# Mixer projections reordered: values first, row statistics deferred into them, every projection pair sharing its S4·R22 product

A Trainium2 kernel in Tile, reviewed for correctness before it was run.

## The reference

~~~python
import jax, jax.numpy as jnp
from jax import lax
import numpy as np
D_MODEL = 1024
BATCH = 1
SEQ = 1024
DEPTH = 1
CHUNK = 64
RET_HEADS = 4
RET_QK_DIM = 256
RET_V_DIM = 256
RET_QK = RET_HEADS * RET_QK_DIM
RET_V = RET_HEADS * RET_V_DIM
POOL_WINDOWS = (2, 4, 8, 16)
POOL_GROUPS = 4
POOL_GROUP_DIM = 256
POOL_WIDTH = POOL_GROUPS * POOL_GROUP_DIM
N_BRANCH = 2
IN_WIDTH = 2 * RET_QK + 2 * RET_V + POOL_WIDTH + N_BRANCH * D_MODEL
D_FF = 2816
ROPE_BASE = 10000.0
NORM_EPS = 1e-6
FFN_RES_WEIGHT = 0.5
kernel_name = "hybrid_retention_pool_macaron"
def rmsnorm(x, g):
    xf = x.astype(jnp.float32)
    y = xf * lax.rsqrt(jnp.mean(xf * xf, axis=-1, keepdims=True) + NORM_EPS)
    return (y * g.astype(jnp.float32)).astype(x.dtype)
def swiglu_ffn(x, w_in, w_out):
    gate, up = jnp.split(x @ w_in, 2, axis=-1)
    return (jax.nn.silu(gate) * up) @ w_out
def rotary(x):
    s, d = x.shape[1], x.shape[-1]
    half = d // 2
    inv_freq = ROPE_BASE ** (-jnp.arange(half, dtype=jnp.float32) / half)
    ang = jnp.arange(s, dtype=jnp.float32)[:, None] * inv_freq[None, :]
    cos = jnp.cos(ang)[None, :, None, :].astype(x.dtype)
    sin = jnp.sin(ang)[None, :, None, :].astype(x.dtype)
    x1, x2 = x[..., :half], x[..., half:]
    return jnp.concatenate([x1 * cos - x2 * sin, x1 * sin + x2 * cos], axis=-1)
def retention(q, k, v):
    b, s, h, dk = q.shape
    dv = v.shape[-1]
    nc = s // CHUNK
    log_gamma = jnp.log(1.0 - 2.0 ** (-5.0 - jnp.arange(h, dtype=jnp.float32)))
    idx = jnp.arange(CHUNK, dtype=jnp.float32)
    inner_decay = jnp.exp(log_gamma[:, None, None] * jnp.abs(idx[:, None] - idx[None, :]))
    q_decay = jnp.exp(log_gamma[None, :] * (idx[:, None] + 1.0))
    k_decay = jnp.exp(log_gamma[None, :] * (CHUNK - 1.0 - idx[:, None]))
    chunk_decay = jnp.exp(log_gamma * CHUNK)
    qc = q.reshape(b, nc, CHUNK, h, dk)
    kc = k.reshape(b, nc, CHUNK, h, dk)
    vc = v.reshape(b, nc, CHUNK, h, dv)
    scores = jnp.einsum("bnchd,bnshd->bnhcs", qc, kc) * inner_decay[None, None]
    inner = jnp.einsum("bnhcs,bnshe->bnche", scores, vc)
    def step(state, inp):
        q_i, k_i, v_i = inp
        cross = jnp.einsum("bchd,bhde->bche", q_i * q_decay[None, :, :, None], state)
        new_state = state * chunk_decay[None, :, None, None] + jnp.einsum(
            "bchd,bche->bhde", k_i * k_decay[None, :, :, None], v_i)
        return new_state, cross
    state0 = jnp.zeros((b, h, dk, dv), jnp.float32)
    xs = (qc.transpose(1, 0, 2, 3, 4), kc.transpose(1, 0, 2, 3, 4), vc.transpose(1, 0, 2, 3, 4))
    _, cross = lax.scan(step, state0, xs)
    out = inner + cross.transpose(1, 0, 2, 3, 4)
    return out.reshape(b, s, h, dv)
def multiscale_pool(p, w_group, scale):
    b, s, _ = p.shape
    pf = p.astype(jnp.float32).reshape(b, s, POOL_GROUPS, POOL_GROUP_DIM)
    cs = jnp.concatenate([jnp.zeros((b, 1, POOL_GROUPS, POOL_GROUP_DIM), jnp.float32),
                          jnp.cumsum(pf, axis=1)], axis=1)
    t = jnp.arange(s, dtype=jnp.float32)
    outs = []
    for g, w in enumerate(POOL_WINDOWS):
        cs_g = cs[:, :, g]
        shifted = jnp.pad(cs_g[:, : s + 1 - w], ((0, 0), (w - 1, 0), (0, 0)))
        count = jnp.minimum(t + 1.0, float(w))[None, :, None]
        outs.append((cs_g[:, 1:] - shifted) / count - pf[:, :, g])
    pooled = jnp.stack(outs, axis=2)
    mixed = jnp.einsum("bsgc,gcd->bsgd", pooled, w_group.astype(jnp.float32))
    return (mixed.reshape(b, s, POOL_WIDTH) * scale.astype(jnp.float32)).astype(p.dtype)
def setup_inputs(seed: int = 0) -> dict:
    key = jax.random.key(seed)
    ks = jax.random.split(key, 20)
    f32 = jnp.float32
    def nrm(k, shape, fan_in):
        return jax.random.normal(k, shape, f32) * (fan_in ** -0.5)
    def gain(k, shape):
        return 1.0 + 0.02 * jax.random.normal(k, shape, f32)
    return {
        "x": jax.random.normal(ks[0], (BATCH, SEQ, D_MODEL), f32),
        "norm_ffn1": gain(ks[1], (DEPTH, D_MODEL)),
        "ffn1_w_in": nrm(ks[2], (DEPTH, D_MODEL, 2 * D_FF), D_MODEL),
        "ffn1_w_out": nrm(ks[3], (DEPTH, D_FF, D_MODEL), D_FF),
        "norm_mix": gain(ks[4], (DEPTH, D_MODEL)),
        "w_in": nrm(ks[5], (DEPTH, D_MODEL, IN_WIDTH), D_MODEL),
        "gate_bias": 0.02 * jax.random.normal(ks[6], (DEPTH, N_BRANCH, D_MODEL), f32),
        "pool_w": nrm(ks[7], (DEPTH, POOL_GROUPS, POOL_GROUP_DIM, POOL_GROUP_DIM), POOL_GROUP_DIM),
        "pool_scale": gain(ks[8], (DEPTH, POOL_WIDTH)),
        "w_ret_up": nrm(ks[9], (DEPTH, RET_V, D_MODEL), RET_V),
        "w_pool_up": nrm(ks[10], (DEPTH, POOL_WIDTH, D_MODEL), POOL_WIDTH),
        "w_out": nrm(ks[11], (DEPTH, D_MODEL, D_MODEL), D_MODEL),
        "norm_ffn2": gain(ks[12], (DEPTH, D_MODEL)),
        "ffn2_w_in": nrm(ks[13], (DEPTH, D_MODEL, 2 * D_FF), D_MODEL),
        "ffn2_w_out": nrm(ks[14], (DEPTH, D_FF, D_MODEL), D_FF),
        "norm_final": gain(ks[15], (D_MODEL,)),
    }
def reference(x, norm_ffn1, ffn1_w_in, ffn1_w_out, norm_mix, w_in, gate_bias, pool_w,
              pool_scale, w_ret_up, w_pool_up, w_out, norm_ffn2, ffn2_w_in, ffn2_w_out,
              norm_final):
    b, s, _ = x.shape
    split_points = [RET_QK, 2 * RET_QK, 2 * RET_QK + RET_V, 2 * RET_QK + 2 * RET_V,
                    2 * RET_QK + 2 * RET_V + POOL_WIDTH]
    h = x
    for l in range(DEPTH):
        h = h + FFN_RES_WEIGHT * swiglu_ffn(rmsnorm(h, norm_ffn1[l]), ffn1_w_in[l], ffn1_w_out[l])
        u = rmsnorm(h, norm_mix[l])
        proj = u @ w_in[l]
        q, k, v, g_ret, p, gates = jnp.split(proj, split_points, axis=-1)
        q = rotary(q.reshape(b, s, RET_HEADS, RET_QK_DIM))
        k = rotary(k.reshape(b, s, RET_HEADS, RET_QK_DIM)) * (RET_QK_DIM ** -0.5)
        v = v.reshape(b, s, RET_HEADS, RET_V_DIM)
        ret = retention(q.astype(jnp.float32), k.astype(jnp.float32), v.astype(jnp.float32))
        ret = ret * lax.rsqrt(jnp.mean(ret * ret, axis=-1, keepdims=True) + NORM_EPS)
        ret = ret.reshape(b, s, RET_V).astype(proj.dtype) * jax.nn.silu(g_ret)
        pool_out = multiscale_pool(p, pool_w[l], pool_scale[l])
        gate = jax.nn.sigmoid(gates.reshape(b, s, N_BRANCH, D_MODEL) + gate_bias[l])
        merged = gate[:, :, 0] * (ret @ w_ret_up[l]) + gate[:, :, 1] * (pool_out @ w_pool_up[l])
        h = h + merged @ w_out[l]
        h = h + FFN_RES_WEIGHT * swiglu_ffn(rmsnorm(h, norm_ffn2[l]), ffn2_w_in[l], ffn2_w_out[l])
    return rmsnorm(h, norm_final)
_drawn_inputs = setup_inputs
def setup_inputs(seed=0):
    import zlib
    import numpy as np
    out = dict(_drawn_inputs(seed))
    spreads = {}
    factors = {'norm_ffn1': 5.562,
     'norm_mix': 3.919,
     'gate_bias': 8.0,
     'pool_scale': 20.9,
     'norm_ffn2': 21.38,
     'norm_final': 8.187}
    for name, (base, spread) in spreads.items():
        noise = np.random.default_rng([zlib.crc32(name.encode()), seed]).standard_normal(out[name].shape)
        drawn = base * np.exp(spread * noise) if base else spread * noise
        out[name] = __import__('jax').numpy.asarray(drawn.astype(out[name].dtype))
    for name, factor in factors.items():
        out[name] = (out[name] * factor).astype(out[name].dtype)
    return out
~~~

## The kernel before

This version passed the check below.

Parts that the change does not touch are left out, as marked.

~~~python
from collections import deque
from contextlib import ExitStack, contextmanager
from itertools import chain
import numpy as np
import concourse.bass as bass
from concourse import mybir
from concourse._compat import with_exitstack
F32 = mybir.dt.float32
F32R = mybir.dt.float32r
BF16 = mybir.dt.bfloat16
AF = mybir.ActivationFunctionType
ALU = mybir.AluOpType
ADD, SUB, MUL = ALU.add, ALU.subtract, ALU.mult
P = 128
S = 1024
D = 1024
KT = D // P
H = S // 2
DFF = 2816
FT = DFF // P
FH = FT // 2
NH = 4
HD = 256
CHUNK = 64
EPS = 1e-6
V_FFN1, V_MIX, V_FFN2, V_FINAL, V_SCALE, V_B0, V_B1, V_ONE = (i * KT for i in range(8))
NV = 8 * KT
C_ID, C_ONE, C_CNT, C_KDEC, C_QDEC = 0, P, 2 * P, 2 * P + 64, 2 * P + 72
NC = 2 * P + 80
SPAN = 2 * P
LOG_DECAY = np.log(1.0 - 2.0 ** (-5.0 - np.arange(NH, dtype=np.float64)))
N_PS, N_SUM, N_IDLE = 6, 2, 6
LINE, APART = 64, 22
N_MV, N_T4, N_RAW, N_WT, N_TL, N_C2 = 28, 9, 4, 5, 4, 8
LOOK = 4
BY_OPERAND = (0, 4, 1, 3, 2, 6, 5)
class Flow:
# ... lines 38 to 54 left out
    def until(self, ready):
        while not ready():
            self.back.popleft()()
    def add(self, *work):
        self.back.extend(work)
@with_exitstack
def block_kernel(ctx: ExitStack, tc, x, x_tok, vecs, f1_in, f1_out, w_in, w_v, pool_w, w_ret, w_pool, w_o,
# ... lines 62 to 70 left out
    cp = ctx.enter_context(tc.tile_pool(name="cp", bufs=1))
    sb = ctx.enter_context(tc.tile_pool(name="sb", bufs=1))
    ps = ctx.enter_context(tc.tile_pool(name="ps", bufs=N_PS, space=bass.MemoryType.PSUM))
    dr = ctx.enter_context(tc.tile_pool(name="dr", bufs=1, space=bass.MemoryType.DRAM))
    def mv(name):
        return sb.tile([P, 2, H], F32R, tag="mv", bufs=N_MV, name=name)
    def wt(name, at=0):
        w = sb.tile([P, S + LINE], F32R, tag="wt", bufs=N_WT, name=name)
        return w[:, at : at + S].rearrange("p (z i c) -> p z i c", z=2, i=4)
    def raw(name):
        return sb.tile([P, S], F32, tag="raw", bufs=N_RAW, name=name)
    def tl(name):
        return sb.tile([P, S], F32, tag="tl", bufs=N_TL, name=name)
    def t4(name):
        return sb.tile([P, S], F32, tag="t4", bufs=N_T4, name=name)
    def c2(name):
        return sb.tile([P, H], F32, tag="c2", bufs=N_C2, name=name)
    def bank(name):
        return ps.tile([P, H], F32, tag="ps", name=name)
    def sum_bank(name):
        return ps.tile([P, H], F32, tag="sum", bufs=N_SUM, name=name)
    def load(dst, src):
        nc.sync.dma_start(dst, src)
    def eights(name):
        return sb.tile([P, 32], F32, tag="ss", bufs=2, name=name)[:, :8]
    def spill(name, n, width=S):
        return [dr.tile([P, width], F32, tag=f"{name}{i}", name=f"{name}{i}") for i in range(n)]
    def half(t, j):
        return t[:, j * H : (j + 1) * H]
    LO, HI = slice(0, HD), slice(HD, H)
# ... lines 101 to 125 left out
    vec = cp.tile([P, NV], F32, name="vec")
    neg = cp.tile([P, NV], F32, name="neg")
    cst = cp.tile([P, NC], F32, name="cst")
    load(vec, vecs)
    warm = cp.tile([P, 1], F32, name="warm")
# ... lines 131 to 133 left out
    cp.tile([P, 8], F32, name="line")
    zero = sb.tile([P, 2 * H], BF16, tag="c2", bufs=N_C2, name="zero")[:, :H]
# ... lines 136 to 141 left out
    ones_r = cp.tile([P, P], F32R, name="ones_r")
    def inverse_root(sums, n, name):
        m = sums.shape[-1]
        def st(k):
            return sb.tile([P, 8], F32, tag="st", bufs=10, name=f"{name}{k}")[:, :m]
# ... lines 147 to 152 left out
        r = sb.tile([P, 8], F32, tag="rt", bufs=3, name=f"{name}r")[:, :m]
# ... lines 154 to 161 left out
    def spread(r, name):
        n = r.shape[-1]
        b = bank(f"{name}b")[:, : n * P]
        r2 = sb.tile([P, 2, 8], F32R, tag="r2", bufs=1, name=f"{name}r2")
        split(r2[:, 0, :n], r2[:, 1, :n], r)
        for z in range(2):
            dg = sb.tile([P, H], F32R, tag="c2", bufs=N_C2, name=f"{name}dg{z}")[:, : n * P]
# ... lines 169 to 190 left out
    class Next(Norm):
        def __init__(self, name, gain, keep=None):
            super().__init__(name)
            self.gain, self.keep = gain, keep
# ... lines 195 to 208 left out
        def g(self, mt, v=None):
            if self.gain is None:
                return None
            v = vec if v is None else v
            return v[:, self.gain + mt : self.gain + mt + 1]
        def r11(self, i):
# ... lines 215 to 217 left out
        def r22(self, i):
            if self.gain is None:
                return
            R22 = self.tiles[i + 4, 1]
            act(R22, R22, AF.Copy, scale=self.g(i + 4))
        def less(self, dst, a, b, i):
            if self.gain is None:
                tt(dst, a, b, SUB)
            else:
                stt(dst, b, self.g(i, neg), a, MUL, ADD)
        def t2(self, i):
            R11, R12, R22 = self.tiles[i, 0], self.tiles[i, 1], self.tiles[i + 4, 1]
            t1 = self.t1s[i] = c2(f"{self.name}t1{i}")
            tt(t1, R12, R11, SUB)
            self.less(R11, R22, t1, i)
            self.put("T2", i, R11)
        def t1(self, i):
            self.put("T1", i, self.t1s.pop(i), self.g(i))
        def t3(self, i):
            R12, R22 = self.tiles[i, 1], self.tiles[i + 4, 1]
            self.less(R12, R22, R12, i)
            self.put("T3", i, R12)
        def r21(self, i):
            self.put("R21", i, self.tiles[i + 4, 0], self.g(i + 4))
        def p22(self, i):
            self.put("R22", i, self.tiles[i + 4, 1])
        def t4_(self, i):
            R21, T2 = self.tiles[i + 4, 0], self.tiles[i, 0]
            if self.gain is None:
                tt(R21, R21, T2, SUB)
            else:
                stt(R21, R21, self.g(i + 4), T2, MUL, SUB)
            self.put("T4", i, R21)
        def blocks(self, R, tags, over=False):
            left, x = dict(zip(("y3", "y2", "y4") if over else ("y1", "y3", "y2", "y4"), tags)), {}
            def sums(z):
                for i in range(2):
                    m = self.M[R, 2 * i + z]
                    v = c2(f"{self.name}x{i}{z}")
                    tt(v, m[:, 0].bitcast(F32), m[:, 1].bitcast(F32), ADD)
                    x.update({(i, j, z): half_of(v, j) for j in range(2)})
            def difference(n, z):
# ... lines 260 to 262 left out
                tt(to, p, q, SUB)
                if n not in left:
                    m, at = self.M[R, z], HI
                else:
                    tag, bufs = left[n]
                    if (R, n) not in self.made:
                        self.made[R, n] = sb.tile([P, 2, H], F32R, tag=tag, bufs=bufs, name=f"{self.name}{R}{n}")
# ... lines 270 to 272 left out
                if z and n == "y4":
                    self.ready.add(R)
            work = []
            for z in range(2):
                work.append(lambda z=z: (sums(z), difference("y1", z)))
                work.append(lambda z=z: difference("y3", z))
                work.append(lambda z=z: (difference("y2", z), difference("y4", z)))
            return work
        def block(self, R, n, z):
            if isinstance(n, str):
                flow.until(lambda: R in self.ready)
                return self.Y[R, n, z]
            return parts(self.operand(R, 2 * n[0] + z), (LO, HI)[n[1]])
        def work(self, *steps):
            for f in steps:
                for i in range(4):
                    flow.add(lambda f=f, i=i: f(i))
        def stats(self, sums=None, between=()):
            def roots():
                t = sums if sums is not None else token_sums(self.ssq, range(8), self.name)
                self.r_tok = inverse_root(t, D, self.name)
            def rows():
                rb = t4(f"{self.name}rb")
                for q in range(2):
                    copy(half(rb, q), spread(self.r_tok[:, 4 * q : 4 * q + 4], f"{self.name}{q}"))
                self.rb = rb
            flow.add(roots, *between, rows)
        def operand(self, n, i):
            flow.until(lambda: (n, i) in self.M)
            return self.M[n, i]
        def rms(self):
            flow.until(lambda: self.rb is not None)
            return self.rb
    class Group(list):
        pass
    def strassen(nx, wa, wb, name, evac, end, begin=None, shared=(), dest=None):
        t = {}
        def blocks():
            ra, rb = raw(f"{name}ra"), raw(f"{name}rb")
            load(ra, wa)
            load(rb, wb)
            t.update(L11=half(ra, 0), L12=half(ra, 1), L21=half(rb, 0), L22=half(rb, 1))
        def combine(n, a, b, op):
            t[n] = c2(f"{name}{n}")
            tt(t[n], t[a], t[b], op)
        def prep_w(n):
            def go():
                if n == "L11":
                    blocks()
                elif n in ("S2", "S3") and "S1" not in t:
                    combine("S1", "L21", "L22", ADD)
                if n == "S2":
                    combine("S2", "S1", "L11", SUB)
                elif n == "S3":
                    t["S3"] = t["L21"]
                    tt(t["S3"], t["L11"], t["L21"], SUB)
                if n == "S4" or 3 in shared and n == "S1":
                    t["S4"] = t["S2"]
                    tt(t["S4"], t["L12"], t["S2"], SUB)
                t["w", n] = weights(t[n], f"{name}w{n}")
            return go
# ... lines 334 to 336 left out
        def u(n):
            t[n] = c2(f"{name}{n}")
            return t[n]
        def b1():
            if begin:
                begin()
            t["a"] = bank(f"{name}a")
            prod("a", "L11", "R11", True, False)
            t["b"] = sum_bank(f"{name}b")
            with soon():
                copy(t["b"], t["a"])
        def b6():
            prod("b", "S2", "T2", False, False)
            with soon():
                copy(u("v"), t["b"])
        def fourth():
            if "b5" in t and "p7" in t:
                with soon():
                    evac((1, 1), t["b"], t["p7"])
        def b5():
            prod("b", "S1", "T1", False, False)
            t["b5"] = True
            fourth()
        def b7():
            t["e"] = bank(f"{name}e")
            prod("e", "S3", "T3", True, False)
            with soon():
                copy(u("p7"), t["e"])
            fourth()
        def b2():
            prod("a", "L12", "R21", False, True)
            with soon():
                evac((0, 0), t["a"], None)
        def b3():
            prod("b", "S4", "R22", False, True)
            with soon():
                evac((0, 1), t["b"], None)
        def b4():
            prod("e", "L22", "T4", False, True)
            with soon():
                evac((1, 0), t["e"], t["v"])
        def last(f):
# ... lines 379 to 383 left out
            return go
        g = Group([(prep_w("L11"), b1), (prep_w("S2"), b6), (prep_w("S1"), b5), (prep_w("S3"), b7),
                   (prep_w("L12"), b2), (prep_w("S4"), last(b3)), (prep_w("L22"), last(b4))])
        g.t, g.name, g.dest = t, name, dest
        g.finish = {3: last(lambda: evac((0, 1), t["b"], dest((0, 1)))), 2: lambda: evac((0, 0), t["a"], dest((0, 0)))}
        return g
    def common(nx, A, B, n):
        src, to, which, R = ("L12", "a", (0, 0), "R21") if n == 2 else ("S4", "b", (0, 1), "R22")
        w, t, a, b = {}, {}, A.t, B.t
        def prep1():
            w["x"] = weights(a[src], f"{A.name}wx{n}", APART)
            s = t["s"] = c2(f"{A.name}s12{n}")
            tt(s[:, LO], b[src][:, LO], b[src][:, HI], ADD)
            tt(s[:, HI], s[:, LO], a[src][:, LO], SUB)
            w["s12"] = weights(s, f"{A.name}ws12{n}", APART)
        def prep2():
            s = a[src] if n == 3 else c2(f"{A.name}s34{n}")
            tt(s[:, LO], a[src][:, LO], b[src][:, LO], SUB)
            tt(s[:, HI], a[src][:, HI], t["s"][:, HI], SUB)
            w["s34"] = weights(s, f"{A.name}ws34{n}", APART)
        def prep3():
            w["y"] = weights(b[src][:, HI], f"{A.name}wy{n}", APART)
        def prod(dst, k, at, m, start=False):
            for z in range(2):
                mm3(dst, parts(w[k], at + z), nx.block(R, m, z), start and z == 0, z == 1)
        def one():
            x, y = (bank(f"{A.name}{k}{n}") for k in "xy")
            t["x"], t["A"], t["B"] = x, A.dest(which), B.dest(which)
            prod(x[:, LO], "x", 0, (0, 0), True)
            with soon():
                copy(t["A"][:, LO], x[:, LO])
            prod(y[:, HI], "s12", 0, "y1", True)
            with soon():
                copy(t["B"][:, HI], y[:, HI])
            prod(a[to][:, LO], "x", 2, (1, 0))
        def two():
            x = t["x"]
            prod(x[:, LO], "s12", 2, "y2")
            with soon():
                tt(t["A"][:, HI], x[:, LO], t["B"][:, HI], ADD)
            prod(a[to][:, HI], "s34", 2, (1, 1))
            with soon():
                A.finish[n]()
        def three():
            x = t["x"]
            prod(b[to][:, LO], "y", 0, "y4")
            prod(x[:, LO], "s34", 0, "y3")
            with soon():
                copy(t["B"][:, LO], x[:, LO])
                tt(t["B"][:, HI], x[:, LO], t["B"][:, HI], ADD)
                B.finish[n]()
        return [(prep1, one), (prep2, two), (prep3, three)]
    BY_SUM = (0, 3, 1, 4, 2, 6, 5)
    def pairs(nx, groups, first, behind=2, start=2):
        groups = list(groups)
        for n in range(0, len(groups), 2):
            shared = (3,) if start <= n < len(groups) - behind else ()
            two = [g(shared) for g in groups[n : n + 2]]
            if n == 0:
                for m in first:
                    yield from (g[m] for g in two)
            if n == start - 2:
                flow.add(*nx.blocks("R22", [("tl", N_TL)] * 4))
            if n == 0:
                continue
            for g in two:
                yield from (g[m] for m in BY_SUM if m != 5 or not shared)
            if shared:
                yield from common(nx, *two, 3)
    def then(step, work):
        def body():
            step[1]()
            flow.add(*work)
        return step[0], body
    def pairs_of_both(nx, groups, first, some):
        groups = list(groups)
        A, B = (g(()) for g in groups[:2])
        steps = [g[m] for m in first for g in (A, B)]
        n = 2
        if len(groups) % 2:
            C = groups[n](())
            steps += [C[m] for m in BY_SUM]
            n += 1
        tl_, t4_ = ("tl", N_TL), ("t4", N_T4)
        steps[-1] = then(steps[-1], nx.blocks("R22", [t4_, tl_, t4_], True))
        yield from steps
        for k, n in enumerate(range(n, len(groups), 2)):
            A, B = (g((2, 3) if k >= some else (3,)) for g in groups[n : n + 2])
            yield A[0]
            yield B[0]
            if k < some:
                yield A[4]
                yield then(B[4], nx.blocks("R21", [tl_] * 3, True)) if k == some - 1 else B[4]
            elif k > some:
                yield from common(nx, A, B, 2)
            yield from (A[3], A[1], B[3], B[1], A[2], B[2])
            if k != some:
                yield from common(nx, A, B, 3)
                yield A[6]
                yield B[6]
            else:
                yield from common(nx, A, B, 2)
                yield A[6]
                yield B[6]
                yield from common(nx, A, B, 3)
    def two_by_two(groups, order, between=None):
        groups = list(groups)
        for z in range(0, len(groups), 2):
            pair = [g() for g in groups[z : z + 2]]
            for n in order:
                a, b = (steps[n] for steps in pair)
                yield a
                def both(b=b, z=z, n=n):
                    b[1]()
                    if between:
                        between(z // 2, n)
                yield b[0], both
    def plain(M, nk, src, name, evac, begin=None):
        t = {}
        for q in range(0, nk, 4):
# ... lines 504 to 510 left out
            def body(q=q):
                if q == 0:
                    t["dst"] = [f(f"{name}d{j}") for j, f in enumerate((sum_bank, bank))]
                for i in range(4):
                    w = parts(t[q], i)
                    m = [parts(M(q + i)[j]) for j in range(2)]
                    first, final = q + i == 0, q + i == nk - 1
                    for j in range(2):
                        mm(t["dst"][j], w[0], m[j][0], start=first, stop=False)
                        mm(t["dst"][j], w[0], m[j][1], start=False, stop=False)
                    for j in range(2):
                        mm(t["dst"][j], w[1], m[j][0], start=False, stop=final)
                if q + 4 == nk:
                    evac(t["dst"])
            yield prep, body
    def ffn_in(nx, w, ops, name, start=None):
        R, T, B, T4 = ops
        hid = {}
        def group(g):
            gate_up = {}
            def dest(which):
                tile, j = which
                if tile not in gate_up:
                    gate_up[tile] = (tl if start and g == 0 else t4)(f"{name}{'gu'[tile]}{g}")
                return half(gate_up[tile], j)
            later = []
# ... lines 537 to 587 left out
        return pairs_of_both(nx, (group(g) for g in order), BY_OPERAND, 2)
    def plain_group(nx, blocks, name, evac, end):
        t, w = {}, {}
        def step(o, i, j):
            def prep():
                if j == 0:
# ... lines 594 to 607 left out
    def ffn_out(nx, ops, ready, w, res, name, sink, end, last=None):
# ... lines 609 to 611 left out
        def rows():
            t["rb"] = sb.tile([P, S], F32, tag="mv", bufs=N_MV, name=f"{name}rb")
# ... lines 614 to 620 left out
        TOP, LOW = range(4), range(4, 8)
        def kept(store, n, k):
            if k % 2 == 0:
                store[k // 2] = sb.tile([P, S], F32, tag="mv", bufs=N_MV, name=f"{name}{n}{k}")
# ... lines 625 to 686 left out
        def step(n, f, k, where, start, after):
            o = {}
            def prep():
                L, X = f(k)
# ... lines 691 to 724 left out
        def after1(i):
            p1s[i] = c2(f"{name}p1{i}")
            with soon():
                copy(p1s[i], bk["a", i])
        def after6(i):
            onto(i, 1, "b", i)
        def after2(i):
# ... lines 732 to 734 left out
        def after7(i):
            onto(i + 4, 1, "b", i)
            if last:
                done(i + 4, 0, "b", i, None)
                if i == 3:
                    flow.add(*last.turned(acc))
        def after5(i):
            done(i + 4, 1, "a", i)
            if i == 3:
# ... lines 744 to 752 left out
        for k in range(FH):
            yield step("p1", p1, k, "a", True, after1)
            yield step("p6", p6, k, "b", True, after6)
        for k in range(FH):
            yield step("p2", p2, k, "a", False, after2)
            yield step("p7", p7, k, "b", False, after7)
        for k in range(FH):
            yield step("p5", p5, k, "a", True, after5)
        for k in range(FH):
            yield step("p3", p3, k, "a", False, after3)
        if not last:
            for k in range(FH):
                yield step("p4", p4, k, "b", False, after4)
            return
        L, X = {}, {}
        def turned(n, k):
            mm3(last.bank(n), parts(X[k], slice(n * P, (n + 1) * P)), parts(L[k]), False, k == FH - 1)
        def near(k):
            def prep():
# ... lines 772 to 793 left out
        for n in (2, 3):
            yield far(n)
    first = Next("n1", V_FFN1)
    xt = {mt: t4(f"x{mt}") for mt in range(KT)}
    ra, rb = raw("ra"), raw("rb")
    lead = half(ra, 0), half(ra, 1), half(rb, 0), half(rb, 1)
    def quarters(j, mts):
        for mt in mts:
            first.tiles[mt, j] = half(xt[mt], j)
            load(first.tiles[mt, j], x[mt, :, j * H : (j + 1) * H])
    load(lead[0], f1_in[0, 0, :, :H])
    quarters(0, range(4))
# ... lines 806 to 811 left out
    load(cst, consts)
    flow.add(lambda: copy(ones_r, ones))
    first.work(first.r11, first.r21, first.r12, first.r22, first.p22, first.t2, first.t3, first.t1, first.t4_)
    x_sums = eights("x_sums")
    def x_square(t):
        r = tl(f"xs{t}")
        load(r, x_tok[t])
        act(r, r, AF.Square, accum_out=x_sums[:, t : t + 1])
    for t in range(8):
        flow.add(lambda t=t: x_square(t))
    first.stats(x_sums)
    ops1 = spill("r", FH), spill("t", FH), spill("b", FH), spill("m", FH, H)
    h1, h2 = spill("h1", KT), spill("h2", KT)
    qs, ks, gs, pooled = (spill(n, KT) for n in ("q", "k", "g", "p"))
    vs = spill("v", 4, 4 * H)
    gates = spill("gt", 2 * KT)
    pm, ret = spill("pm", KT), spill("ret", KT)
    def ffn1():
        for n, step in enumerate(ffn_in(first, f1_in, ops1, "a", lead)):
            flow.rate = 1
            yield step
        flow.rate = 2
        yield from ffn_out(first, ops1, ops_done["a"], f1_out, x, "b", mix.quarter, end1)
    mix = Next("n2", V_MIX, h1)
    def end_of(nx):
        def end(part):
            if part == 4:
                nx.stats(between=[lambda f=f, i=i: f(i) for f in (nx.r21, nx.t4_) for i in range(4)])
            else:
                nx.work(*{2: (nx.r11,), 5: (nx.r22, nx.p22), 3: (nx.t2, nx.t1, nx.t3)}[part])
        return end
    end1 = end_of(mix)
    tab, stored = {}, set()
    def await_stored(*names):
        flow.until(lambda: stored.issuperset(names))
    def rotary_tables():
        for n, z in (("cos", 0), ("sin", 1)):
            tab[n] = t4(n)
            load(tab[n], rope[z])
            tt(tab[n], tab[n], mix.rms(), MUL)
    def project(kind, n):
        at = {"q": 0, "k": KT, "g": 3 * KT, "p": 4 * KT, "t": 5 * KT}[kind] + 2 * n
        name = f"{kind}{n}"
        pair = []
        scaled = kind in "gpt"
        def dest(which):
            if not pair:
                pair.extend((t4(f"{name}A"), t4(f"{name}B")))
            return half(pair[which[0]], which[1])
        def evac(which, in0, in1):
            j, dst = which[1], dest(which)
            if in1 is not None:
                tt(dst, in0, in1, ADD)
            elif scaled and mix.rb is not None:
                tt(dst, in0, half(mix.rb, j), MUL)
                return
            else:
                copy(dst, in0)
            if scaled and mix.rb is not None:
                tt(dst, dst, half(mix.rb, j), MUL)
            elif scaled:
                flow.add(lambda: tt(dst, dst, half(mix.rms(), j), MUL))
        def rotate(j):
            t = {}
            def a():
                if not tab:
                    rotary_tables()
                t["b"], t["c"] = c2(f"{name}b{j}"), c2(f"{name}c{j}")
                t["A"], t["B"] = (half(z, j) for z in pair)
                t["cos"], t["sin"] = half(tab["cos"], j), half(tab["sin"], j)
# ... lines 882 to 889 left out
            return a, b, c
        def keep(dst):
            for i, z in enumerate(pair):
                load(dst[2 * n + i], z)
            stored.add(name)
# ... lines 895 to 905 left out
        def window(i):
            win = 2 << n
            t = {}
            def double(step):
                s = t.get("s", pair[i])
                o = t["s"] = t4(f"{name}s{i}_{step}")
                tt(o[:, step:], s[:, step:], s[:, : S - step], ADD)
                copy(o[:, :step], s[:, :step])
            def mean():
                z, s = pair[i], t["s"]
                edge = sb.tile([P, 16], F32, tag="edge", bufs=2, name=f"{name}e{i}")
                tt(edge, s[:, :16], cst[:, C_CNT + 16 * n : C_CNT + 16 * n + 16], MUL)
                tt(edge, edge, z[:, :16], SUB)
                stt(s, s, 1.0 / win, z, MUL, SUB)
                copy(s[:, :16], edge)
                load(pooled[2 * n + i], s)
                if i:
                    stored.add(name)
            return *(lambda b=b: double(1 << b) for b in range(n + 1)), mean
        def end():
            if kind in "qk":
                flow.add(*rotate(0), *rotate(1), lambda: keep(qs if kind == "q" else ks))
            elif kind == "p":
                flow.add(*window(0), *window(1))
            else:
                f = swish if kind == "g" else gate
                flow.add(lambda: f(0), lambda: f(1))
        return lambda shared: strassen(mix, w_in[at], w_in[at + 1], name, evac, end, shared=shared, dest=dest)
    def values():
        nx, kept, two = mix, {}, {}
        def fetch(name, *rows):
            r = raw(name)
            for z, (k, o) in enumerate(rows):
                load(half(r, z), w_v[k, :, o * H : (o + 1) * H])
            return half(r, 0), half(r, 1)
        def block(n, k):
            if n in ("L11", "L12", "L22"):
                at, o = (4 if n[2] == "2" else 0), (1 if n[1] == "2" else 0)
                if k % 2 == 0:
                    two[n] = fetch(f"v{n}{k}", (at + k, o), (at + k + 1, o))
                return two[n][k % 2]
            if n == "S1":
                return two.pop(("S1", k))
            if n == "S3":
                L11, L21 = fetch(f"v{n}{k}", (k, 0), (k, 1))
                tt(L11, L11, L21, SUB)
                return L11
            L21, L22 = fetch(f"v{n}a{k}", (k, 1), (k + 4, 1))
            L11, L12 = fetch(f"v{n}b{k}", (k, 0), *([(k + 4, 0)] if n == "S4" else []))
            tt(L22, L21, L22, ADD)
            two["S1", k] = L22
            tt(L21, L22, L11, SUB)
            if n == "S2":
                return L21
            tt(L12, L12, L21, SUB)
            return L12
        bk = {}
        def step(L, R, k, where, start, after):
            w = []
            def prep():
# ... lines 966 to 968 left out
                if start and k == 0:
                    for i in range(4):
                        bk[where, i] = (sum_bank if where == "b" and i < N_SUM else bank)(f"v{L}{i}")
                m = nx.operand(R, k)
                for i in range(4):
                    mm3(bk[where, i], parts(m, slice(i * P, (i + 1) * P)), w, start and k == 0, k == 3)
                    if k == 3:
                        with soon():
                            after(i, bk[where, i])
            return prep, body
        def store(o, j, i, src):
            to = vs[2 * o + j].rearrange("p (h t c) -> p h t c", h=2, t=4)
            load(to[:, :, i], src.rearrange("p (h c) -> p h c", h=2))
            if i == 3:
                stored.update(f"v{h}{j}" for h in (2 * o, 2 * o + 1))
        def keep(n, i):
            if i % 2 == 0:
                kept[n, i // 2] = t4(f"v{n}{i}")
            return half(kept[n, i // 2], i % 2)
        def old(n, i):
            return half(kept[n, i // 2], i % 2)
        def result(o, j, n):
            def after(i, b):
                c = c2(f"vc{o}{j}{i}")
                if n is None:
                    copy(c, b)
                else:
                    tt(c, b, old(n, i), ADD)
                flow.add(lambda: store(o, j, i, c))
            return after
        def after1(i, b):
            copy(keep("h", i), b)
        def after6(i, b):
            tt(old("h", i), b, old("h", i), ADD)
        def after5(i, b):
            f = keep("f", i)
            copy(f, b)
            flow.add(lambda: tt(f, f, old("h", i), ADD))
        def product(L, R, where, start, f):
            return [step(L, R, k, where, start, f) for k in range(4)]
        yield from product("L11", "R11", "a", True, after1)
        yield from product("L12", "R21", "a", False, result(0, 0, None))
        for p in zip(product("S2", "T2", "b", True, after6), product("S1", "T1", "a", True, after5)):
            yield from p
        yield from product("S4", "R22", "a", False, result(0, 1, "h"))
        yield from product("S3", "T3", "b", True, result(1, 1, "f"))
        yield from product("L22", "T4", "b", False, result(1, 0, "h"))
        flow.add(units[0].loads)
    heavy = [(kind, n) for n in range(4) for kind in "pqk"]
    light = [(kind, n) for kind, m in (("t", 8), ("g", 4)) for n in range(m)]
    order, left = light[:2], light[2:10]
    for n, o in enumerate(heavy):
        order.append(o)
        if n % 3 != 1:
            order.append(left.pop(0))
    def projections():
        for n, step in enumerate(pairs(mix, (project(*o) for o in order), range(7), 0)):
            if n == 28:
                flow.rate = 1
            yield step
        yield from values()
        for o in light[10:]:
            g = project(*o)(())
            yield from (g[m] for m in BY_SUM)
        flow.rate = 2
    M = {}
    def pool(n):
        Mg, w = {}, []
        def prep():
            await_stored(f"p{n}")
            for i in range(2):
                r = raw(f"pl{n}{i}")
                load(r, pooled[2 * n + i])
                Mg[i] = [operand(half(r, j), f"pl{n}{i}{j}") for j in range(2)]
            r = raw(f"pw{n}")
            load(half(r, 0), pool_w[n])
            w.append(weights(half(r, 0), f"pw{n}"))
        def body():
            for i in range(2):
                mt = 2 * n + i
                dst = [f(f"px{mt}{j}") for j, f in enumerate((sum_bank, bank))]
                for kt in range(2):
                    for j in range(2):
# ... lines 1052 to 1059 left out
    def pool_up():
        gate = {}
        for mt in range(KT):
# ... lines 1063 to 1066 left out
            def evac(dst, mt=mt):
                gt = gate.pop(mt)
                for j in range(2):
                    tt(half(gt, j), dst[j], half(gt, j), MUL)
# ... lines 1071 to 1093 left out
    class Unit:
        def __init__(self, h, nh):
            self.h, self.nh, self.name = h, nh, f"{h}{nh}"
        def loads(self):
            await_stored(f"q{self.h}", f"k{self.h}", f"v{self.name}")
            at = slice(self.nh * H, (self.nh + 1) * H)
            self.src = {}
            r = self.src["v"] = tl(f"v{self.name}")
            load(r, vs[self.h // 2 * 2 + self.nh][:, self.h % 2 * S : (self.h % 2 + 1) * S])
            for n, spilled in (("q", qs), ("k", ks)):
                r = self.src[n] = tl(f"{n}{self.name}")
                for i in range(2):
                    load(half(r, i), spilled[2 * self.h + i][:, at])
            if self.nh == 0:
                self.dec = sb.tile([P, H], F32, tag="dec", bufs=1, name=f"dec{self.h}")
# ... lines 1109 to 1126 left out
        def scores(self):
            self.sm = []
            for j in range(2):
# ... lines 1130 to 1140 left out
                m = sb.tile([P, 2, H], F32R, tag="t4", bufs=N_T4, name=f"sm{self.name}{j}")
# ... lines 1142 to 1154 left out
        def update(self, s):
# ... lines 1156 to 1162 left out
            m = sb.tile([P, 2, H], F32R, tag="t4", bufs=N_T4, name=f"state{self.name}{s}")
# ... lines 1164 to 1320 left out
    def handed(nx, last):
        f = after(nx)
        def between(pair, n):
            if pair == 0:
                return
# ... lines 1326 to 1338 left out
    class Last(Norm):
# ... lines 1340 to 1349 left out
        def turned(self, acc):
            def gains():
                self.row = sb.tile([P, S], F32, tag="mv", bufs=N_MV, name=f"{self.name}row")
                load(self.row, g_row)
                self.ssq_e = eights(f"{self.name}sse")
            def done(n):
                o = self.rows[n] = sb.tile([P, S], F32, tag="mv", bufs=N_MV, name=f"{self.name}o{n}")
# ... lines 1357 to 1359 left out
                v = self.sums[n] = sb.tile([P, 8], F32, tag="st", bufs=10, name=f"{self.name}e{n}")[:, :1]
# ... lines 1361 to 1375 left out
        def finish(self, n):
            o, b = self.rows[n], self.banks[n]
            def st(k):
                return sb.tile([P, 8], F32, tag="st", bufs=10, name=f"{self.name}{k}{n}")[:, :1]
# ... lines 1380 to 1395 left out
        def end(self, part):
# ... lines 1397 to 1399 left out
            at = {}
            def stats():
                r = inverse_root(token_sums(self.ssq, range(tokens.start // P, tokens.stop // P), "fin0"), D, "fin0")
                at["b"] = spread(r, "fin0")
# ... lines 1404 to 1439 left out
def lay_out(i):
    def tiles(w):
        k, n = w.shape
        return w.reshape(k // P, P, n // P, P).transpose(2, 1, 0, 3).reshape(n // P, P, k)
    def pairs(w):
        t = tiles(w)
        return np.stack([t[:FT], t[FT:]], axis=1)
# ... lines 1447 to 1472 left out
def kernel(**inputs):
# ... lines 1474 to 1478 left out
    args = [nc.dram_tensor(f"in_{n}", a.shape, F32, kind="ExternalInput").ap() for n, a in arrays.items()]
    args.append(nc.dram_tensor("out_0", (KT, P, S), F32, kind="ExternalOutput").ap())
    args.append(nc.dram_tensor("out_1", (4, P, D), F32, kind="ExternalOutput").ap())
# ... lines 1482 to 1488 left out
~~~

## The change

The value projection moves to the front of the mixer phase. Its seven Strassen products then run while the last normalised operands are still being prepared, and the row statistics are queued once its second set of PSUM banks is free. The products are regrouped so that U2 = P1 + P6 stays in the "a" banks and P5 + P3 in the "b" banks, with P1 set aside in small tiles. The z=1 blocks of R22 are built between the two halves of the row broadcast. All eleven remaining pairs can then use the shared product, so `pairs` loses its special first case.

~~~diff
--- before.py
+++ after.py
@@ -290,14 +290,16 @@
         def stats(self, sums=None, between=()):
             def roots():
                 t = sums if sums is not None else token_sums(self.ssq, range(8), self.name)
                 self.r_tok = inverse_root(t, D, self.name)
-            def rows():
-                rb = t4(f"{self.name}rb")
-                for q in range(2):
-                    copy(half(rb, q), spread(self.r_tok[:, 4 * q : 4 * q + 4], f"{self.name}{q}"))
-                self.rb = rb
-            flow.add(roots, *between, rows)
+            def row(q):
+                if not q:
+                    self.row = t4(f"{self.name}rb")
+                copy(half(self.row, q), spread(self.r_tok[:, 4 * q : 4 * q + 4], f"{self.name}{q}"))
+                if q:
+                    self.rb = self.row
+            n = max(0, len(between) - 3)
+            flow.add(roots, *between[:n], lambda: row(0), *between[n:], lambda: row(1))
         def operand(self, n, i):
             flow.until(lambda: (n, i) in self.M)
             return self.M[n, i]
         def rms(self):
@@ -433,24 +435,15 @@
                 tt(t["B"][:, HI], x[:, LO], t["B"][:, HI], ADD)
                 B.finish[n]()
         return [(prep1, one), (prep2, two), (prep3, three)]
     BY_SUM = (0, 3, 1, 4, 2, 6, 5)
-    def pairs(nx, groups, first, behind=2, start=2):
+    def pairs(nx, groups):
         groups = list(groups)
         for n in range(0, len(groups), 2):
-            shared = (3,) if start <= n < len(groups) - behind else ()
-            two = [g(shared) for g in groups[n : n + 2]]
-            if n == 0:
-                for m in first:
-                    yield from (g[m] for g in two)
-            if n == start - 2:
-                flow.add(*nx.blocks("R22", [("tl", N_TL)] * 4))
-            if n == 0:
-                continue
+            two = [g((3,)) for g in groups[n : n + 2]]
             for g in two:
-                yield from (g[m] for m in BY_SUM if m != 5 or not shared)
-            if shared:
-                yield from common(nx, *two, 3)
+                yield from (g[m] for m in BY_SUM if m != 5)
+            yield from common(nx, *two, 3)
     def then(step, work):
         def body():
             step[1]()
             flow.add(*work)
@@ -835,9 +828,9 @@
     mix = Next("n2", V_MIX, h1)
     def end_of(nx):
         def end(part):
             if part == 4:
-                nx.stats(between=[lambda f=f, i=i: f(i) for f in (nx.r21, nx.t4_) for i in range(4)])
+                nx.work(nx.r21, nx.t4_)
             else:
                 nx.work(*{2: (nx.r11,), 5: (nx.r22, nx.p22), 3: (nx.t2, nx.t1, nx.t3)}[part])
         return end
     end1 = end_of(mix)
@@ -931,9 +924,9 @@
                 f = swish if kind == "g" else gate
                 flow.add(lambda: f(0), lambda: f(1))
         return lambda shared: strassen(mix, w_in[at], w_in[at + 1], name, evac, end, shared=shared, dest=dest)
     def values():
-        nx, kept, two = mix, {}, {}
+        nx, kept, two, p1s = mix, {}, {}, {}
         def fetch(name, *rows):
             r = raw(name)
             for z, (k, o) in enumerate(rows):
                 load(half(r, z), w_v[k, :, o * H : (o + 1) * H])
@@ -986,48 +979,47 @@
                 kept[n, i // 2] = t4(f"v{n}{i}")
             return half(kept[n, i // 2], i % 2)
         def old(n, i):
             return half(kept[n, i // 2], i % 2)
-        def result(o, j, n):
+        def result(o, j, other=None):
             def after(i, b):
                 c = c2(f"vc{o}{j}{i}")
-                if n is None:
+                if other is None:
                     copy(c, b)
                 else:
-                    tt(c, b, old(n, i), ADD)
+                    tt(c, b, other(i), ADD)
                 flow.add(lambda: store(o, j, i, c))
+                if (o, j, i) == (0, 0, 3):
+                    nx.stats(between=nx.blocks("R22", [("tl", N_TL)] * 4))
             return after
         def after1(i, b):
+            p1s[i] = c2(f"vp1{i}")
+            copy(p1s[i], b)
+        def after6(i, b):
             copy(keep("h", i), b)
-        def after6(i, b):
-            tt(old("h", i), b, old("h", i), ADD)
         def after5(i, b):
-            f = keep("f", i)
-            copy(f, b)
-            flow.add(lambda: tt(f, f, old("h", i), ADD))
+            copy(keep("f", i), b)
         def product(L, R, where, start, f):
             return [step(L, R, k, where, start, f) for k in range(4)]
         yield from product("L11", "R11", "a", True, after1)
-        yield from product("L12", "R21", "a", False, result(0, 0, None))
-        for p in zip(product("S2", "T2", "b", True, after6), product("S1", "T1", "a", True, after5)):
+        for p in zip(product("S2", "T2", "a", False, after6), product("S1", "T1", "b", True, after5)):
             yield from p
-        yield from product("S4", "R22", "a", False, result(0, 1, "h"))
-        yield from product("S3", "T3", "b", True, result(1, 1, "f"))
-        yield from product("L22", "T4", "b", False, result(1, 0, "h"))
-        flow.add(units[0].loads)
+        yield from product("S4", "R22", "b", False, result(0, 1, lambda i: old("h", i)))
+        yield from product("L12", "R21", "b", True, result(0, 0, lambda i: p1s.pop(i)))
+        yield from product("S3", "T3", "a", False, result(1, 1, lambda i: old("f", i)))
+        yield from product("L22", "T4", "a", False, result(1, 0))
     heavy = [(kind, n) for n in range(4) for kind in "pqk"]
     light = [(kind, n) for kind, m in (("t", 8), ("g", 4)) for n in range(m)]
-    order, left = light[:2], light[2:10]
+    order, left = [], light[:10]
     for n, o in enumerate(heavy):
         order.append(o)
-        if n % 3 != 1:
+        if n % 6 != 1:
             order.append(left.pop(0))
     def projections():
-        for n, step in enumerate(pairs(mix, (project(*o) for o in order), range(7), 0)):
-            if n == 28:
-                flow.rate = 1
-            yield step
         yield from values()
+        flow.rate = 1
+        yield from pairs(mix, (project(*o) for o in order))
+        flow.add(units[0].loads)
         for o in light[10:]:
             g = project(*o)(())
             yield from (g[m] for m in BY_SUM)
         flow.rate = 2
~~~

## The check

The check is the build for the chip, then a run in the instruction-level simulator with its race detector on. The run must end, and the outputs must be finite and agree with the reference within bounds. The ways it can end:

A. it passes
B. a data race: two accesses to the same memory (SBUF, PSUM or DRAM) that nothing orders, a PSUM bank conflict among them
C. a semaphore race: a wait that different increments can meet, or an increment or clear that is not ordered with a wait and can change what the wait sees
D. deadlock or hang: instructions wait on each other for ever, whether the build finds the cycle, the simulator stops, or the run times out
E. NaN or inf turns up in an output or on the way
F. wrong values: finite, but they differ from the reference by more than the check allows
G. a read of memory that was never written or still holds another tile's data, or an access out of bounds
H. the build refuses the kernel: no space, an operand or instruction that the hardware rules do not allow, or a check of the builder such as low-precision accumulation
I. the chip stops the program with an error

## The review, before the run

**Algebra of `values`.**
- "a" holds P1, and `after1` copies it to `p1s`. S2·T2 is added with start False, so `h` = P1+P6 = U2.
- "b" holds P5, copied to `f`. S4·R22 is added, and `result(0, 1, old h)` gives P5+P3+U2 = C12.
- "b" restarts with L12·R21, and adding `p1s` gives C11.
- S3·T3 onto "a" gives U3, and adding `f` gives C22. L22·T4 onto "a" gives C21; `t4_` stores R21−T2, so the sign is right.
- `two["S1", k]` is still filled by S2 one step before S1 pops it.

**PSUM banks (6 `ps`, 2 `sum`).**
- "a" takes 4 `ps`; "b" takes 2 `sum` and 2 `ps`. All eight are busy until `result(0, 0)`.
- `nx.stats` is queued at `(0, 0, 3)`, after the last "b" evacuation. Two `ps` banks are then free for the statistics and `spread`.
- The first pair's `b1` and `b7` need two more `ps`, and row 1's bank precedes them in code.

**Written bits.** `copy(t["b"], t["a"])` seeds a `sum` bank by an engine write. The Trainium skill's PSUM page says such a write leaves the bits alone, so they must already be set. `values` last wrote the `sum` banks as full 512-column groups with start on the first matmul, which leaves every column set. The new accumulations onto "a" and "b" follow full-width groups too.

**c2 (8 slots).**
- `p1s` holds 4 from P1 to `result(0, 0)`. `t1s` needs 4 together, because T2's `mv` tiles come before T1's. 4+4 fits, and the rate-2 queue should drain `t1s` during the eleven p4 steps anyway.
- `result(0, 1)` adds 4 to `p1s`, giving 8. The next four steps pop up to 8 items, enough for those stores.
- Around L22·T4, code order shows about 4 (C22) + 4 (C21) + S1 + S2 = 10. The excess tiles wait only for `store` DMAs, which depend on nothing but their own source. They can be scheduled early, so no cycle forms.

**t4 (9 slots).** New during `values`: `h` 2, `f` 2 and `rb` 1. A heavy later point is after (q0, k0): `rb`, cos, sin, four q/k tiles and two of the next pair, which is 9. `keep` frees q0 before p1's tiles come. The old order had the same succession at rate 1.

**mv.** The seven operand sets take 28 of 28. If the squares occupy an `mv` slot, the last T4 tile waits for `roots`. `roots` needs only `result(0, 0)`, which needs R21, so there is no cycle there either.

**tl (4 slots), the place that deserves the least trust.**
- The four R22 blocks fill the tag. `flow.add(units[0].loads)` now directly follows the pairs.
- Preparation runs `LOOK` = 4 steps ahead, so the loads may be traced before the last `common` bodies that read y1 to y4.
- The three loads then wait for those matmuls. The matmuls need only weights, banks and destination tiles allocated earlier, nothing behind the loads, so the wait should resolve.

**Queue logic.**
- `stats` with six block items gives n = 3: roots, z=0 blocks, row 0, z=1 blocks, row 1. `rb` is set only after row 1. With `between=()` it is roots, row 0, row 1.
- R22's `M` entries exist by then, because S4·R22 has consumed them.
- `mix.rms()` has no visible caller before the statistics are queued. `evac` handles `rb` still being None.
- R21 and T4 are queued by `end(4)` before any `values` body asks for them.

**Counts.** `n % 6 != 1` drops n = 1 and 7, so 10 light groups join 12 heavy ones. That makes 22 groups and 11 full pairs. In `BY_SUM` order S2 is built before the shared S1 step turns it into S4.

**Numerics.** One more pair uses the nested product, in the split form the others already use. Values are otherwise the same sums in fp32.

**Left open.** Hidden callers of `pairs` or `end_of` would break. Only one call of each is visible.

Chances: A 77%, B 1%, C 1%, D 11%, E 1%, F 4%, G 2%, H 2%, I 1%.
Forecast: A.

## The result

The version passed the check. It also gave the right result on a Trainium2 chip.

## An earlier try

An earlier version of this change deadlocked:

~~~text
DeadlockException: Deadlock detected!
Tile dec1_10892 (needed by I-10893, InstDMACopy from kernel.py::93) is waiting for a slot of tag 'dec' of pool 'sb' (bufs=1); all of that tag's slots are held by dec0_10251.
Tile n2sum_6192 (needed by I-6193, InstMatmult from kernel.py::159) is waiting for a slot of tag 'ps' of pool 'ps' (bufs=6); all of that tag's slots are held by vL110_6037, vL111_6038, vL112_6039, vL113_6040, vS12_6178, vS13_6179.
Tile vL12w1_6446 (needed by I-6447, InstTensorCopy from kernel.py::106) is waiting for a slot of tag 'wt' of pool 'sb' (bufs=5); all of that tag's slots are held by vL12w0_6431, vS4w0_6303, vS4w1_6336, vS4w2_6377, vS4w3_6407.
Tile vL120_6511 (needed by I-6515, InstMatmult from kernel.py::121) is waiting for a slot of tag 'sum' of pool 'ps' (bufs=2); all of that tag's slots are held by vS10_6176, vS11_6177.
Tile vS32_6548 (needed by I-6549, InstDMACopy from kernel.py::93) is waiting for a slot of tag 'raw' of pool 'sb' (bufs=4); all of that tag's slots are held by vL120_6428, vL122_6461, vS30_6504, vS31_6529.
If the tiles on a line above must be live at the same time, raise bufs= for their tag or give some of them another tag.
[cut]
~~~

From that version to this one:

~~~diff
--- before.py
+++ after.py
@@ -824,19 +824,18 @@
             flow.rate = 1
             yield step
         flow.rate = 2
         yield from ffn_out(first, ops1, ops_done["a"], f1_out, x, "b", mix.quarter, end1)
     mix = Next("n2", V_MIX, h1)
     def end_of(nx):
         def end(part):
             if part == 4:
                 nx.work(nx.r21, nx.t4_)
-                nx.stats(between=nx.blocks("R22", [("tl", N_TL)] * 4))
             else:
                 nx.work(*{2: (nx.r11,), 5: (nx.r22, nx.p22), 3: (nx.t2, nx.t1, nx.t3)}[part])
         return end
     end1 = end_of(mix)
     tab, stored = {}, set()
     def await_stored(*names):
         flow.until(lambda: stored.issuperset(names))
     def rotary_tables():
         for n, z in (("cos", 0), ("sin", 1)):
@@ -983,18 +982,20 @@
             return half(kept[n, i // 2], i % 2)
         def result(o, j, other=None):
             def after(i, b):
                 c = c2(f"vc{o}{j}{i}")
                 if other is None:
                     copy(c, b)
                 else:
                     tt(c, b, other(i), ADD)
                 flow.add(lambda: store(o, j, i, c))
+                if (o, j, i) == (0, 0, 3):
+                    nx.stats(between=nx.blocks("R22", [("tl", N_TL)] * 4))
             return after
         def after1(i, b):
             p1s[i] = c2(f"vp1{i}")
             copy(p1s[i], b)
         def after6(i, b):
             copy(keep("h", i), b)
         def after5(i, b):
             copy(keep("f", i), b)
         def product(L, R, where, start, f):
~~~

## Which parts matter

Each of these was run through the same check:

- the change without its part at lines 294 to 299 (from `def rows():`) of the kernel before: passed the check
- the change without its part at lines 839 to 839 (from `nx.stats(between=[lambda f=f, i=i: f(i) for f in (nx.r21, nx.t4_) for `) of the kernel before: passed the check

## Why

The version passes because the statistics enter the queue where the PSUM banks they wait for can be released by work already traced before them. The earlier try decides this. Its only difference is where `nx.stats(between=nx.blocks("R22", [("tl", N_TL)] * 4))` is called.

**The earlier deadlock, in code order.**
- The "a" banks `vL110_6037` to `vL113_6040` come first, then `vS12_6178` and `vS13_6179`, then `n2sum_6192`. The waiter is traced after all six holders, which fill tag `ps` (N_PS = 6).
- The "a" banks stay until L22·T4 is evacuated. The S1 banks stay until `result(0, 1)` has read S4·R22.
- The S4 weights, `vS4w0_6303` onwards, are traced after `n2sum_6192`. So the holders need later work before they release.
- The report lists `vS4w0` to `vS4w3` as still held and no S1 weight. S1 had therefore finished and S4 had not.

**The closing link (inferred).**
- `n2sum` is traced just after S1's first body, the second of eight interleaved S2/S1 steps. Row 0 is the fourth queue item after `roots`.
- The `h` and `f` tiles first appear in the seventh and eighth steps, so `rb` precedes both in tag `t4`, if about one queue item or more drains per step.
- Tiles of one tag are first written in code order, so `copy(keep("f", i), b)` stands behind `rb`. `rb` waits for `spread`, `spread` for `n2sum`, `n2sum` for an S1 bank, and that bank for the copy.
- The rest of the report is cut and `Flow` is not fully shown, so this link is not proved.

**Why the present order holds.**
- `if (o, j, i) == (0, 0, 3):` queues the statistics after the last evacuation of L12·R21, so two `ps` banks come free.
- The tiles those evacuations allocate are c2 tiles, traced before the statistics. `h` and `f` also precede `rb`.
- S3 and L22 accumulate onto "a" and take no new bank.

**Runs with a part left out.**
- Keeping the single `rows` passed, so splitting the broadcast into two rows is not needed for this check.
- Keeping the old line 839 also passed. The statistics are then queued twice, and the first `roots` stands ahead of the eight `r21` and `t4_` items. A statistics call early in the queue is therefore not harmful in itself. The earlier try queued it behind those eight items, where it met the S1 banks already claimed.

**Values.**
- `product("S2", "T2", "a", False, after6)` keeps P1 in the banks, so `h` is P1+P6. With True there, `h` would be P6 alone, and C12, C22 and C21 would be wrong (not run).
- S4 adds to P5 in "b", and `p1s` returns P1 to C11.
- The later seed `copy(t["b"], t["a"])` relies on written bits that the full-width L12·R21 group leaves set in the `sum` banks.

**Not settled.** The pass shows that the tl, c2 and mv counts work out in this schedule. It does not show how much slack each has.

## On a chip

The result above says that this version also ran correctly on a Trainium2 chip, so little is left open for that run. The Trainium skill's PSUM page says written bits persist between kernels and that VectorE and ScalarE writes never change them; in the mixer phase the seeded `copy(t["b"], t["a"])` finds those bits set by the matmuls of `values`, by the code shown; what sets them before any seed in the first FFN is in lines left out.

## The review in hindsight

The forecast was right. The step that decided it was the bank count: "All eight are busy until `result(0, 0)`", followed by the observation that the statistics are queued after the last "b" evacuation. The earlier try deadlocked over exactly those `ps` banks.

The weakness is the ranking. The review named tl as the place deserving least trust and gave the PSUM point three lines. For `values` it listed `t4` only as a count ("`h` 2, `f` 2 and `rb` 1") and did not ask in which order those tiles are first written. The order of `rb` against `h` and `f` is probably what turned the earlier bank wait into a cycle, and the queue positions in `stats` and `values` let a reader estimate it, up to the drain rate of `Flow`, which is not fully shown.

Two slot arguments ended in "should": "the rate-2 queue should drain `t1s`" and "the wait should resolve". The pass agrees with them, but the review did not close them with a line.

## What to carry to other kernels

When deferred work that needs a PSUM bank is queued beside a phase that fills all the banks, find its place in code order and ask whether the holders' release depends on anything traced after it. Consider a place before the last free bank is claimed or after some are freed, and repeat the check there; here the late place passed, and so did a run that queued the work both earlier and at the late place, while a queue position in between deadlocked. Besides counting slots per tag, check the order of first writes within the tag, since a tile that waits can hold back later tiles even when slots are free.
